# A change to a kernel

A Trainium2 kernel in Tile. Each change is traced through the code before it is run; then its result is given, and at the end why.

## The inputs

From the reference program:

~~~python
D_MODEL = 1024
BATCH = 1
SEQ = 512
DEPTH = 1
D_PLE = 256
HEAD_DIM = 64
ROPE_DIM = HEAD_DIM // 4
ROPE_THETA = 500000.0
N_HEADS_A = 8
N_HEADS_B = 8
WIDTH_A = N_HEADS_A * HEAD_DIM
WIDTH_B = N_HEADS_B * HEAD_DIM
N_IDX_HEADS = 8
IDX_DIM = 64
TOPK_MAX = 256
Q_BLOCK = 128
EPS = 1e-6
NEG = -1e30
SPLITS = (WIDTH_A, HEAD_DIM, HEAD_DIM, WIDTH_A,
          N_IDX_HEADS * IDX_DIM, IDX_DIM, N_IDX_HEADS,
          WIDTH_B, WIDTH_B, WIDTH_B, N_HEADS_B, WIDTH_B)
D_IN = sum(SPLITS)
DEPTH_2 = 2
GRID_W = 64
CTX_LEN = 256
D_MIX = D_MODEL
BRANCH_W = D_MIX // 2
A_HEADS = 8
A_QK = BRANCH_W // (2 * A_HEADS)
A_V = 2 * A_QK
CONV_W = 3
C_HEADS = 8
C_HEAD_DIM = BRANCH_W // C_HEADS
NA_KH = 8
NA_KW = 16
D_GROUPS = 8
D_GROUP_W = BRANCH_W // D_GROUPS
ROPE_BASE = 10000.0
N_EVEN = (DEPTH_2 + 1) // 2
N_ODD = DEPTH_2 // 2
EVEN_IN = 8 * BRANCH_W
ODD_IN = 6 * BRANCH_W
_drawn_inputs = setup_inputs
def setup_inputs(seed=0):
    out = dict(first_inputs(seed))
    for name, value in second_inputs(seed + 1).items():
        if name != "x":
            out[name + "_2"] = value
    return out
def setup_inputs(seed=0):
    import zlib
    import numpy as np
    out = dict(_drawn_inputs(seed))
    spreads = {}
    factors = {'g_post': 13.034,
     'g_ple': 17.108,
     'lam_a_2': 64.0,
     'subln_a_2': 34.301,
     'rpb_c_2': 38.17,
     'b_mod_2': 7.485,
     'norm_pre_2': 2.787,
     'norm_post_2': 3.896}
    for name, (base, spread) in spreads.items():
        noise = np.random.default_rng([zlib.crc32(name.encode()), seed]).standard_normal(out[name].shape)
        drawn = base * np.exp(spread * noise) if base else spread * noise
        out[name] = __import__('jax').numpy.asarray(drawn.astype(out[name].dtype))
    for name, factor in factors.items():
        out[name] = (out[name] * factor).astype(out[name].dtype)
    return out
~~~

## The kernel

This version passes the check below. Parts that the changes do not touch are left out, as marked.

~~~python
import math
from contextlib import ExitStack
import numpy as np
import concourse.bass as bass
import concourse.bacc as bacc
import concourse.tile as tile
from concourse import mybir
from concourse.bass_utils import run_bass_kernel_spmd
F32 = mybir.dt.float32
F32R = mybir.dt.float32r
BF16 = mybir.dt.bfloat16
AF = mybir.ActivationFunctionType
ALU = mybir.AluOpType
AX = mybir.AxisListType
PSUM = bass.MemoryType.PSUM
T = 512
L = 256
# ... lines 18 to 20 left out
FILL = -3.0e38
# ... lines 22 to 79 left out
def host_arrays(I):
# ... lines 81 to 87 left out
    A["ctx"] = f(I["ctx_2"].reshape(L, D))
# ... lines 89 to 107 left out
    A["ident"] = np.eye(128, dtype=np.float32)
    A["cosA"], A["sinA"] = rope_tables()
    return A
class Filler:
    def __init__(self):
        self.q, self.done, self.cost = [], set(), 0
    def add(self, name, gen, cost):
        self.q.append((name, gen, cost))
        self.cost += cost
    def step(self):
        name, gen, cost = self.q[0]
        c = next(gen, None)
        if c is None:
            self.q.pop(0)
            self.done.add(name)
            return 0
        self.cost -= c
        return c
    def pull(self, ns):
        while ns > 0 and self.q:
            ns -= self.step()
    def need(self, name):
        while name not in self.done:
            self.step()
    def drain(self):
        while self.q:
            self.step()
def run(gen):
    for _ in gen:
        pass
class Kernel:
    def __init__(self, tc, nc, A, es):
# ... lines 140 to 143 left out
        P = lambda name, bufs=1, **kw: es.enter_context(tc.tile_pool(name=name, bufs=bufs, **kw))
        self.cst = P("cst")
        self.wpool = P("wpool", 2)
        self.a8 = P("a8", 6)
        self.pacc = P("pacc", 2, space=PSUM)
        self.ptp = P("ptp", 2, space=PSUM)
        self.sm = P("sm", 4)
        nc = self.nc
        self.ident = self.cst.tile([128, 128], F32, name="ident")
        nc.sync.dma_start(self.ident, A["ident"])
# ... lines 154 to 157 left out
    def open_x(self):
        self.xpool_es = ExitStack()
        self.xpool = self.xpool_es.enter_context(
            self.tc.tile_pool(name="xpool", bufs=4, side="right", reuse_waits="tile"))
# ... lines 162 to 164 left out
    def unit(self, pieces, kts, by_k=False):
        nc = self.nc
        n = sum(ap.shape[1] for ap in pieces)
        raw = self.wpool.tile([128, kts, n], F32, tag="raw", name="raw")
        o = 0
        for ap in pieces:
            c = ap.shape[1]
# ... lines 172 to 174 left out
        for i in range(kts * n // 1024 if by_k else n // 128):
            if by_k:
                step = 1024 // n
                src = raw[:, step * i:step * i + step]
            else:
                src = raw[:, :, 128 * i:128 * i + 128]
            hi = self.wpool.tile(list(src.shape), F32R, tag="whi", name="whi", bufs=self.wbufs)
            lo = self.wpool.tile(list(src.shape), F32R, tag="wlo", name="wlo", bufs=self.wbufs)
            nc.scalar.activation(hi, src, AF.Copy)
            self.lo_engine().tensor_tensor(lo, src, hi.bitcast(F32), op=ALU.subtract)
            parts.append((hi, lo))
# ... lines 186 to 190 left out
    def steps_t(self, ps, w, c0, kts, acts, t0, n):
        hi, lo = w[c0 // 128]
        mm = self.nc.tensor.matmul
        for k in range(kts):
# ... lines 195 to 198 left out
            if k % 2:
                yield 6 * n / 2.4
    def steps_n(self, ps, w, c0, n, kts, acts, t0):
        mm = self.nc.tensor.matmul
        per = kts // len(w)
        for k in range(kts):
# ... lines 205 to 210 left out
            if k % 2:
                yield 6 * n / 2.4
    def acc(self, name="acc"):
        return self.pacc.tile([128, 512], F32, tag="acc", name=name)
    def tp(self, name="tp"):
        return self.ptp.tile([128, 512], F32, tag="tp", name=name)
    def small(self, shape, name):
        return self.sm.tile(shape, F32, tag=name, name=name)
    def rstd(self, ss, width, scale=1.0, post=None, name="r"):
        nc = self.nc
        n = ss.shape[1]
        v = self.small([128, n], name + "v")
        nc.gpsimd.tensor_scalar(v, ss, scale / width, EPS, op0=ALU.mult, op1=ALU.add)
        r = self.small([128, n], name + "r")
        nc.gpsimd.tensor_tensor(r, v, self.mhalf[:, 0:n], op=ALU.pow)
        if post is not None:
            r2 = self.small([128, n], name + "p")
            nc.gpsimd.tensor_scalar(r2, r, post, None, op0=ALU.mult)
            r = r2
        return r
    def split_bank(self, hi, lo, src, scale=None):
        nc = self.nc
        if scale is None:
            nc.scalar.activation(hi, src, AF.Copy)
            nc.vector.tensor_tensor(lo, src, hi.bitcast(F32), op=ALU.subtract)
        else:
            nc.scalar.activation(hi, src, AF.Copy, scale=scale)
            nc.vector.scalar_tensor_tensor(lo, src, scale, hi.bitcast(F32), op0=ALU.mult, op1=ALU.subtract)
    def sumsq(self, src, ss, pool, tag):
        junk = pool.tile(list(src.shape), F32, tag=tag, name="junk")
        self.nc.scalar.activation(junk, src, AF.Square, accum_out=ss)
    def norm_cols(self, x, pool):
        nc = self.nc
        ss = self.small([128, 1], "nss")
        xn = pool.tile([128, D], F32, tag="xn", name="xn")
        nc.scalar.activation(xn, x, AF.Square, accum_out=ss)
# ... lines 247 to 249 left out
    def to_T(self, xn, dst, tview, scale=None, bias=None, pool=None):
        nc = self.nc
        for half in range(2):
            ps = self.tp()
            p3 = ps.rearrange("p (k t) -> p k t", k=4)
            for k in range(4):
                kt = 4 * half + k
                nc.tensor.transpose(p3[:, k], xn[:, kt * 128:kt * 128 + 128], self.ident)
# ... lines 258 to 260 left out
            elif bias is None:
                for k in range(4):
                    kt = 4 * half + k
                    hi, lo = tview(dst.hi, half)[:, k], tview(dst.lo, half)[:, k]
                    nc.scalar.activation(hi, p3[:, k], AF.Copy, scale=scale[:, kt:kt + 1])
                    nc.vector.scalar_tensor_tensor(lo, p3[:, k], scale[:, kt:kt + 1], hi.bitcast(F32),
                                                   op0=ALU.mult, op1=ALU.subtract)
            else:
                t = pool.tile([128, 4, 128], F32, tag="modT", name="modT")
                for k in range(4):
                    kt = 4 * half + k
                    nc.scalar.activation(t[:, k], p3[:, k], AF.Identity, bias=bias[:, kt:kt + 1],
                                         scale=scale[:, kt:kt + 1])
                hi, lo = (tview(dst.hi, half), tview(dst.lo, half))
                if len(hi.shape) == 4:
# ... lines 276 to 278 left out
    def new_acts(self, n=4):
        hi = [self.a8.tile([128, 4, 512], F32R, tag="a8", name="ah") for _ in range(n // 2)]
        lo = [self.a8.tile([128, 4, 512], F32R, tag="a8", name="al") for _ in range(n // 2)]
        return Acts(hi, lo, 4)
    def stack_q(self, src, pool, n, name, bufs, scale=None):
# ... lines 284 to 289 left out
    def stack_k(self, srcs, pool, n, name, bufs):
        nc = self.nc
        s = pool.tile([128, 2, 2, n], F32R, tag="kst", name=name, bufs=bufs)
        for src, o in srcs:
            w = src.shape[1]
            for h in range(2):
                own = slice(64 * h, 64 * h + 64)
                hi = s[own, 0, h, o:o + w]
                nc.scalar.activation(hi, src[own], AF.Copy)
# ... lines 299 to 303 left out
    def block1(self):
# ... lines 305 to 312 left out
        nc.gpsimd.affine_select(causal, causal, pattern=[[-1, 128]], compare_op=ALU.is_ge, fill=NEG,
                                base=0, channel_multiplier=1)
        identb = cst.tile([128, 128], BF16, name="identb")
        nc.vector.tensor_copy(identb, self.ident)
# ... lines 317 to 325 left out
        with tc.tile_pool(name="b1in", bufs=2, reuse_waits="tile") as pin:
# ... lines 327 to 337 left out
    def block1_attn(self, hT, ypool, causal, causalb, identb, bf):
# ... lines 339 to 341 left out
        at = es.enter_context(tc.tile_pool(name="at", bufs=2, reuse_waits="tile"))
        ps_s = es.enter_context(tc.tile_pool(name="ps_s", bufs=3, space=PSUM, reuse_waits="tile"))
        ps_pv = es.enter_context(tc.tile_pool(name="ps_pv", bufs=1, space=PSUM, reuse_waits="tile"))
# ... lines 345 to 349 left out
        def rope(ps, scale=1.0):
            t = at.tile([128, T], F32, tag="tt", name="rt", bufs=3)
            nc.scalar.activation(t, ps, AF.Copy, scale=scale)
            sh = at.tile([128, T], F32, tag="tt", name="rsh", bufs=3)
# ... lines 354 to 360 left out
        ps = self.acc()
        self.gemm_t(ps, w, 0, 8, hT, 0, T)
        kk = self.stack_k([(rope(ps), 0)], at, T, "kk", 3)
        ps = self.acc()
        self.gemm_t(ps, w, 128, 8, hT, 0, T)
        misc = at.tile([128, T], F32, tag="tt", name="misc", bufs=3)
        nc.scalar.activation(misc, ps, AF.Copy)
        pt = self.tp()
        for b in range(4):
            nc.tensor.transpose(pt[:, b * 128:b * 128 + 128], misc[:, b * 128:b * 128 + 128], self.ident)
        p3 = pt.rearrange("p (b c) -> p b c", b=4)
# ... lines 372 to 380 left out
        nc.scalar.activation(f2[fr], f2[fr], AF.Exp)
        nc.scalar.activation(f2[fr], f2[fr], AF.Ln, bias=1.0)
# ... lines 383 to 388 left out
        for u in range(2):
            w = self.unit([w_in[:, 1152 + 256 * u:1408 + 256 * u]], 8)
            for c in range(2):
                ps = self.acc()
                self.gemm_t(ps, w, 128 * c, 8, hT, 0, T)
                qi.append(self.stack_q(rope(ps), at, T, "qi", 4))
        masks = {0: causal}
        def score(b):
            n = 128 * (b + 1)
            sc = at.tile([128, n], F32, tag=f"score{b}", name="score", bufs=1)
            for h in range(8):
                ps = ps_s.tile([128, 512], F32, tag="s", name="dots")
# ... lines 401 to 409 left out
                yield
            nc.gpsimd.affine_select(sc[:, n - 128:n], sc[:, n - 128:n], pattern=[[-1, 128]], compare_op=ALU.is_ge,
                                    fill=FILL, base=0, channel_multiplier=1)
            masks[b] = sc
        def topk(b):
            sc = masks[b]
            for _ in range(16):
                m8 = self.small([128, 8], "m8")
                nc.vector.max(m8, sc)
                nc.vector.match_replace(sc, m8, sc, TAKEN)
                yield
            nc.vector.tensor_scalar(sc, sc, 0.5 * (FILL + TAKEN), NEG, op0=ALU.is_gt, op1=ALU.mult)
            yield
        def softmax(ps, bias, n):
            lm = at.tile([128, T], F32, tag="lm", name="lm", bufs=3)
            nm = self.small([128, 1], "nm")
            z = self.small([128, 1], "z")
            rz = self.small([128, 1], "rz")
            nc.vector.tensor_tensor_reduce(lm[:, 0:n], ps[:, 0:n], bias, scale=-1.0, scalar=3e38, op0=ALU.add,
                                           op1=ALU.min, accum_out=nm)
            nc.scalar.activation(lm[:, 0:n], lm[:, 0:n], AF.Exp, bias=nm, scale=-1.0, accum_out=z)
            nc.vector.reciprocal(rz, z)
            nc.vector.tensor_scalar(lm[:, 0:n], lm[:, 0:n], rz, None, op0=ALU.mult)
            return lm
        def attend(b, qf, kf, biasf, vf, pv, diag):
            n = 128 * (b + 1)
            pts = []
            for h in range(2):
                ps = ps_s.tile([128, 512], F32, tag="s", name="s")
                kh, kl = kf(h)
                q = qf(h)[:, b * 128:b * 128 + 128]
                nc.tensor.matmul(ps[:, 0:n], q, kh[:, 0:n], start=True, stop=False)
                if diag:
                    nc.tensor.matmul(ps[:, n - 128:n], identb, causalb, start=False, stop=False)
                nc.tensor.matmul(ps[:, 0:n], q, kl[:, 0:n], start=False, stop=True)
                p = softmax(ps, biasf(h, b, n), n)
                tp = self.tp()
                for k in range(b + 1):
                    nc.tensor.transpose(tp[:, k * 128:k * 128 + 128], p[:, k * 128:k * 128 + 128], self.ident)
                pt = at.tile([128, T], F32, tag="pt", name="pt", bufs=3)
                if h == 0:
                    nc.scalar.activation(pt[:, 0:n], tp[:, 0:n], AF.Copy)
                else:
                    nc.vector.tensor_copy(pt[:, 0:n], tp[:, 0:n])
                pts.append(pt)
            for k in range(b + 1):
                for h in range(2):
                    nc.tensor.matmul(pv[64 * h:64 * h + 64, b * 128:b * 128 + 128], vf(h, k),
                                     pts[h][:, k * 128:k * 128 + 128], start=k == 0, stop=k == b)
        def finish(j, pv, sg, Y):
            y = at.tile([128, T], F32, tag="tt", name="yo", bufs=3)
            nc.vector.tensor_tensor(y, pv, sg, op=ALU.mult)
            self.split_bank(Y.h(j, 0, T), Y.l(j, 0, T), y, scale=0.5)
        vb = self.a8.tile([128, 4, 512], F32, tag="a8", name="vb")
# ... lines 464 to 466 left out
                  [self.a8.tile([128, 4, 512], F32R, tag="a8", name="ybl")], 4)
        fx, qa, sgs = {}, {}, {}
        def vproj(u):
            w = self.unit([w_in[:, 2760 + 256 * u:3016 + 256 * u]], 8, by_k=True)
            for b in range(4):
                ps = self.acc()
                yield from self.steps_n(ps[:, 0:256], w, 0, 256, 8, hT, b * 128)
                nc.scalar.activation(vb[:, b, 256 * u:256 * u + 256], ps[:, 0:256], AF.Copy)
        def fox_proj(j):
# ... lines 476 to 479 left out
            yield from self.steps_t(ps, w, 0, 8, hT, 0, T)
            q = self.stack_q(ps, at, T, "fq", 4, scale=0.125)
            ps = self.acc()
            yield from self.steps_t(ps, w, 128, 8, hT, 0, T)
            k = self.stack_k([(ps, 0)], at, T, "fk", 3)
            fx[j] = (q, k, cb)
        def gates(nm, col, u):
            w = self.unit([w_in[:, col + 256 * u:col + 256 * u + 256]], 8)
            for c in range(2):
                ps = self.acc()
                yield from self.steps_t(ps, w, 128 * c, 8, hT, 0, T)
# ... lines 491 to 493 left out
                sgs[nm, 2 * u + c] = th
        def dsa_proj(u):
            w = self.unit([w_in[:, 256 * u:256 * u + 256]], 8)
            for c in range(2):
                ps = self.acc()
                yield from self.steps_t(ps, w, 128 * c, 8, hT, 0, T)
                qa[2 * u + c] = self.stack_q(rope(ps, 0.125), at, T, "qa", 4)
        F = Filler()
        tile_ns = 24 * T / 2.4
        F.add("f0", fox_proj(0), 2 * tile_ns)
        for u in range(2):
            F.add(f"v{u}", vproj(u), 2 * tile_ns)
        F.add("gb0", gates("b", 3280, 0), 2 * tile_ns)
        F.add("f1", fox_proj(1), 2 * tile_ns)
        F.add("f2", fox_proj(2), 2 * tile_ns)
        F.add("gb1", gates("b", 3280, 1), 2 * tile_ns)
        F.add("f3", fox_proj(3), 2 * tile_ns)
        F.add("q0", dsa_proj(0), 2 * tile_ns)
        F.add("ga0", gates("a", 640, 0), 2 * tile_ns)
        F.add("q1", dsa_proj(1), 2 * tile_ns)
        F.add("ga1", gates("a", 640, 1), 2 * tile_ns)
        for b in range(1, 4):
            for _ in score(b):
                F.pull(2000)
        tk = (s for b in range(1, 4) for s in topk(b))
        def pull(g, n):
            for _ in range(n):
                next(g, None)
        F.need("f0")
        F.need("v1")
        units = 144
        for j in range(4):
            F.need(f"f{j}")
            q, kf, cb = fx[j]
            pv = ps_pv.tile([128, 512], F32, tag="pv", name="pv")
            for b in range(4):
                pull(tk, 3)
                attend(b, lambda h: q[:, h], lambda h: (kf[:, 0, h], kf[:, 1, h]), lambda h, b, n: cb[:, h, 0:n],
                       lambda h, k: vb[:, k, 128 * j + 64 * h:128 * j + 64 * h + 64], pv, True)
                F.pull(F.cost * (b + 3) / units)
                units -= b + 3
                self.mods_step(1)
            F.need(f"gb{j // 2}")
            finish(j, pv, sgs["b", j], yb)
        run(tk)
        for j in range(4):
            F.need(f"q{j // 2}")
            q = qa[j]
            pv = ps_pv.tile([128, 512], F32, tag="pv", name="pv")
            for b in range(4):
                attend(b, lambda h: q[:, h], lambda h: (kk[:, 0, 0], kk[:, 1, 0]), lambda h, b, n: masks[b][:, 0:n],
                       lambda h, k: va[:, k], pv, False)
                F.pull(F.cost * (b + 3) / units)
                units -= b + 3
                self.mods_step(1)
            F.need(f"ga{j // 2}")
            finish(j, pv, sgs["a", j], ya)
        F.drain()
        es.close()
        return ya, yb
    def merge(self, hT, ya, yb):
# ... lines 555 to 558 left out
        mp = mq.enter_context(tc.tile_pool(name="mp", bufs=3, reuse_waits="tile"))
# ... lines 560 to 563 left out
        for u in range(4):
# ... lines 565 to 567 left out
            for i in range(2):
# ... lines 569 to 572 left out
                tas.append(t)
            wb = self.unit([A["w_merge"][:, D + c:D + c + 256]], 8)
            tbs = []
            for i in range(2):
# ... lines 577 to 580 left out
                tbs.append(t)
# ... lines 582 to 608 left out
    def block1_out(self, mT):
# ... lines 610 to 615 left out
        for b in range(4):
            t = op.tile([128, 256], F32, tag="p", name="p", bufs=2)
            nc.sync.dma_start(t, A["p"][b * 128:b * 128 + 128])
            ps = self.tp()
            for k in range(2):
                nc.tensor.transpose(ps[:, 128 * k:128 * k + 128], t[:, 128 * k:128 * k + 128], self.ident)
# ... lines 622 to 636 left out
        def evac(b, u, ps):
            nc.vector.tensor_copy(os_[b][:, 256 * u:256 * u + 256], ps)
            self.sumsq(ps, sss[b][:, u:u + 1], op, "junk")
            if u == 3:
                s = self.small([128, 1], "sss")
                nc.vector.tensor_reduce(s, sss[b], op=ALU.add, axis=AX.X)
# ... lines 643 to 647 left out
        def evac2(b, u, ps):
# ... lines 649 to 653 left out
            if u == 3:
                s = self.small([128, 1], "sss")
                nc.vector.tensor_reduce(s, sss[b], op=ALU.add, axis=AX.X)
                r = self.rstd(s, D, scale=0.25, post=0.5, name="e")
# ... lines 658 to 678 left out
    def mods_step(self, n):
        for _ in range(n):
            next(self.mods_iter, None)
    def modulation(self):
        nc, A, cst = self.nc, self.A, self.cst
        for l in range(2):
            W = A[f"w_mod{l}"]
            vec = {}
            for nm in ("b_mod", "norm_pre", "norm_post"):
                vec[nm] = cst.tile([128, 24 if nm == "b_mod" else 8], F32, name=f"{nm}{l}")
                nc.scalar.dma_start(vec[nm], A[f"{nm}{l}"].rearrange("(k p) -> p k", p=128))
            for r in range(2):
                self.mods[l, r] = cst.tile([128, 24], F32, name=f"mod{l}_{r}")
            for j in range(24):
# ... lines 693 to 700 left out
                nc.scalar.activation(prt, ps[:, 0:128], AF.Copy)
                yield
                cols = self.tp("modc")
# ... lines 704 to 716 left out
    def col_to_row(self, col, pool, name):
        nc = self.nc
        row = pool.tile([128, D], F32, name=name, bufs=1)
        for half in range(2):
            dg = pool.tile([128, 4, 128], F32, tag="dg", name="dg", bufs=1)
            for k in range(4):
                nc.gpsimd.tensor_scalar(dg[:, k], self.ident, col[:, 4 * half + k:4 * half + k + 1], None, op0=ALU.mult)
# ... lines 724 to 726 left out
            nc.scalar.activation(row[:, 512 * half:512 * half + 512], ps, AF.Copy)
        return row
    def new_ctx_acts(self):
        return Acts([self.a8.tile([128, 8, L], F32R, tag="a8", name="ch")],
                    [self.a8.tile([128, 8, L], F32R, tag="a8", name="cl")], 8)
    def ctx_to_T(self, tiles, mod, pool, dst):
        for b in range(2):
            xn = self.norm_cols(tiles[b], pool)
            self.to_T(xn, dst, lambda t, half: t[0][:, 4 * half:4 * half + 4, b * 128:b * 128 + 128],
                      scale=mod[:, 8:16], bias=mod[:, 0:8], pool=pool)
    def lam_setup(self):
        nc, A, cst = self.nc, self.A, self.cst
        la = cst.tile([128, 4, 32], F32, name="la")
        nc.scalar.dma_start(la, A["lam_a"].partition_broadcast(128))
        pr = cst.tile([128, 2, 32], F32, name="lpr")
        nc.vector.tensor_tensor(pr, la[:, 0::2], la[:, 1::2], op=ALU.mult)
        s = cst.tile([128, 2], F32, name="lsum")
        nc.vector.tensor_reduce(s, pr, op=ALU.add, axis=AX.X)
        nc.scalar.activation(s, s, AF.Exp)
        self.neglam = cst.tile([128, 1], F32, name="neglam")
        nc.vector.tensor_tensor(self.neglam, s[:, 1:2], s[:, 0:1], op=ALU.subtract)
        nc.vector.tensor_scalar(self.neglam, self.neglam, 0.8 - 0.6 * math.exp(0.0), None, op0=ALU.subtract)
        self.subln = cst.tile([128, 1], F32, name="subln")
        nc.scalar.dma_start(self.subln, A["subln"].rearrange("(p o) -> p o", o=1))
        nc.vector.tensor_scalar(self.subln, self.subln, 0.5 * (1.0 - (0.8 - 0.6 * math.exp(0.0))), None, op0=ALU.mult)
        self.convw = cst.tile([128, 4, 3], F32, name="convw")
        for w in range(3):
            nc.scalar.dma_start(self.convw[:, :, w], A["conv"][w].rearrange("(j p) -> p j", p=128))
        nc.vector.tensor_scalar(self.convw, self.convw, 0.5, None, op0=ALU.mult)
    def even(self, hx, hc):
        nc, tc, A = self.nc, self.tc, self.A
        W = A["w_even"]
        N = T + L
        es = ExitStack()
        mp = es.enter_context(tc.tile_pool(name="e_mx", bufs=1, reuse_waits="tile"))
        mx = mp.tile([128, 8, N], F32, name="mx")
        es2 = ExitStack()
        at = es2.enter_context(tc.tile_pool(name="e_at", bufs=2, reuse_waits="tile"))
        ps_s = es2.enter_context(tc.tile_pool(name="e_s", bufs=2, space=PSUM, reuse_waits="tile"))
        cosL = at.tile([128, T], F32, name="cosL", bufs=1)
        sinL = at.tile([128, T], F32, name="sinL", bufs=1)
        nc.scalar.dma_start(cosL, A["cosL"])
        nc.scalar.dma_start(sinL, A["sinL"])
        v = at.tile([128, 6, 512], F32, name="v", bufs=1)
        def proj(w, c0, fx, fc):
            ps = self.acc()
            yield from self.steps_t(ps, w, c0, 8, hx, 0, T)
            fx(ps)
            ps = self.acc()
            yield from self.steps_t(ps[:, 0:L], w, c0, 8, hc, 0, L)
            fc(ps[:, 0:L])
        def rope_proj(w, c0, scale, name):
            t = at.tile([128, N], F32, tag="tt", name=name, bufs=3)
            def fx(ps):
                nc.scalar.activation(t[:, 0:T], ps, AF.Copy, scale=scale)
                sh = at.tile([128, T], F32, tag="sh", name="sh", bufs=1)
                nc.vector.stream_shuffle(sh, t[:, 0:T], XOR8)
                nc.gpsimd.tensor_tensor(t[:, 0:T], t[:, 0:T], cosL, op=ALU.mult)
                nc.vector.tensor_tensor(sh, sh, sinL, op=ALU.mult)
                nc.vector.tensor_tensor(t[:, 0:T], t[:, 0:T], sh, op=ALU.add)
            yield from proj(w, c0, fx, lambda ps: nc.scalar.activation(t[:, T:N], ps, AF.Copy, scale=scale))
            return t
        def stack(t, h, tag, dup, lo_at):
            s = at.tile([96, 2, N], F32R, tag=tag, name=tag, bufs=2)
            for m in range(2):
                src = t[64 * h + 32 * m:64 * h + 32 * m + 32]
# ... lines 793 to 842 stand in the diff
                nc.tensor.transpose(tp[:, 128 * k:128 * k + 128], oT[:, 128 * k:128 * k + 128], self.ident)
            o = tp[:, 0:384].rearrange("p (q d) -> p q d", d=64)
            sq = at.tile([128, 6, 64], F32, tag="y", name="sq", bufs=1)
            nc.scalar.activation(sq, o, AF.Square)
            ss = self.small([128, 6], "ss6")
            nc.vector.tensor_reduce(ss, sq, op=ALU.add, axis=AX.X)
            rz = self.small([128, 6], "rz6")
            nc.vector.reciprocal(rz, zs)
            nc.gpsimd.tensor_tensor(ss, ss, rz, op=ALU.mult)
            nc.gpsimd.tensor_tensor(ss, ss, rz, op=ALU.mult)
            r = self.rstd(ss, 64, name="h")
            nc.gpsimd.tensor_tensor(r, r, rz, op=ALU.mult)
            c = 64 * (h % 2)
            nc.vector.tensor_tensor(yN[:, :, c:c + 64], o, r.unsqueeze(2).broadcast_to((128, 6, 64)), op=ALU.mult)
        def post(j, yN, sg):
            for g in range(2):
                tp = self.tp()
                for k in range(3):
                    nc.tensor.transpose(tp[:, 128 * k:128 * k + 128], yN[:, 3 * g + k], self.ident)
                nc.vector.scalar_tensor_tensor(mx[:, j, 384 * g:384 * g + 384], tp[:, 0:384], self.subln,
                                               sg[:, 384 * g:384 * g + 384], op0=ALU.mult, op1=ALU.mult)
        def gate_into(dst):
            def f(lo, hi):
                def g(ps):
                    nc.scalar.activation(dst[:, lo:hi], ps, AF.Tanh, scale=0.5)
                    nc.vector.scalar_tensor_tensor(dst[:, lo:hi], dst[:, lo:hi], 1.0, ps, op0=ALU.add, op1=ALU.mult)
                return g
            return f(0, T), f(T, N)
        def conv(j):
            w = self.unit([W[:, 2560 + 128 * j:2688 + 128 * j], W[:, 3072 + 128 * j:3200 + 128 * j]], 8)
            z = at.tile([128, N], F32, tag="cv", name="z", bufs=2)
            yield from proj(w, 0, lambda ps: nc.scalar.activation(z[:, 0:T], ps, AF.Copy),
                            lambda ps: nc.scalar.activation(z[:, T:N], ps, AF.Copy))
            yield from proj(w, 128, lambda ps: nc.vector.tensor_tensor(z[:, 0:T], z[:, 0:T], ps, op=ALU.mult),
                            lambda ps: nc.vector.tensor_tensor(z[:, T:N], z[:, T:N], ps, op=ALU.mult))
            y = mx[:, 4 + j]
            cw = self.convw[:, j]
            nc.vector.tensor_scalar(y, z, cw[:, 1:2], None, op0=ALU.mult)
            for s0, s1 in ((0, T), (T, N)):
                nc.vector.scalar_tensor_tensor(y[:, s0 + 1:s1], z[:, s0:s1 - 1], cw[:, 0:1], y[:, s0 + 1:s1],
                                               op0=ALU.mult, op1=ALU.add)
                nc.vector.scalar_tensor_tensor(y[:, s0:s1 - 1], z[:, s0 + 1:s1], cw[:, 2:3], y[:, s0:s1 - 1],
                                               op0=ALU.mult, op1=ALU.add)
            w = self.unit([W[:, 2048 + 128 * j:2176 + 128 * j], W[:, 3584 + 128 * j:3712 + 128 * j]], 8)
            yield from proj(w, 0, lambda ps: nc.vector.tensor_tensor(y[:, 0:T], y[:, 0:T], ps, op=ALU.mult),
                            lambda ps: nc.vector.tensor_tensor(y[:, T:N], y[:, T:N], ps, op=ALU.mult))
            th = at.tile([128, N], F32, tag="cv", name="gth", bufs=2)
            yield from proj(w, 128, *gate_into(th))
            nc.gpsimd.tensor_tensor(y, y, th, op=ALU.mult)
        def vproj(u):
            w = self.unit([W[:, 1024 + 256 * u:1280 + 256 * u]], 8, by_k=True)
            for b in range(6):
                ps = self.acc()
                a, t0 = (hx, 128 * b) if b < 4 else (hc, 128 * (b - 4))
                yield from self.steps_n(ps[:, 0:256], w, 0, 256, 8, a, t0)
                nc.scalar.activation(v[:, b, 256 * u:256 * u + 256], ps[:, 0:256], AF.Copy)
        qk, sgs = {}, {}
        def qk_proj(j):
            w = self.unit([W[:, 128 * j:128 * j + 128], W[:, 512 + 128 * j:640 + 128 * j]], 8)
            q = yield from rope_proj(w, 0, 32 ** -0.5, "qt")
            k = yield from rope_proj(w, 128, 1.0, "kt")
            qk[j] = q, k
        def gate(j):
            w = self.unit([W[:, 1536 + 128 * j:1664 + 128 * j]], 8)
            sg = at.tile([128, N], F32, tag="sg", name="sg", bufs=1)
            yield from proj(w, 0, *gate_into(sg))
            sgs[j] = sg
        def stacks(h):
            q, k = qk[h // 2]
            return stack(q, h % 2, "qs", 64, 32), stack(k, h % 2, "ks", 32, 64)
        tile_ns = 24 * N / 2.4
        F = Filler()
        F.add("qk0", qk_proj(0), 2 * tile_ns)
        for u in range(2):
            F.add(f"v{u}", vproj(u), 2 * tile_ns)
        for j in range(4):
            if j < 3:
                F.add(f"qk{j + 1}", qk_proj(j + 1), 2 * tile_ns)
# ... lines 921 to 953 stand in the diff
        mcT = self.new_ctx_acts()
        for k in (4, 5, 6, 7, 0, 1, 2, 3):
            self.split_bank(mxT.h(k, 0, T), mxT.l(k, 0, T), mx[:, k, 0:T])
        for g in (1, 0):
            k = slice(4 * g, 4 * g + 4)
            self.split_bank(mcT.hi[0][:, k], mcT.lo[0][:, k], mx[:, k, T:N])
        es.close()
        return mxT, mcT
    def residual(self, l, mod, W, jobs, pool, done):
        nc = self.nc
        rows = [self.col_to_row(mod[r][:, 16:24], pool, f"grow{r}") for r in range(2 if l == 0 else 1)]
        os_ = [pool.tile([128, D], F32, name=f"ro{i}") for i in range(len(jobs))]
        sss = [pool.tile([128, 4], F32, name=f"rs{i}") for i in range(len(jobs))]
        for u in range(4):
            w = self.unit([W[:, 256 * u:256 * u + 256]], 8, by_k=True)
            for i, (acts, b, res, r) in enumerate(jobs):
                ps = self.acc()[:, 0:256]
                self.gemm_n(ps, w, 0, 256, 8, acts, 128 * b)
                nc.vector.tensor_copy(os_[i][:, 256 * u:256 * u + 256], ps)
                self.sumsq(ps, sss[i][:, u:u + 1], pool, "junk")
                if u == 3:
                    s = self.small([128, 1], "sss")
                    nc.vector.tensor_reduce(s, sss[i], op=ALU.add, axis=AX.X)
                    rs = self.rstd(s, D, name="o")
                    nc.vector.scalar_tensor_tensor(os_[i], os_[i], rs, rows[r], op0=ALU.mult, op1=ALU.mult)
                    nc.vector.tensor_tensor(res, res, os_[i], op=ALU.add)
                    done(i, res)
    def odd(self, hx, hc):
        nc, tc, A = self.nc, self.tc, self.A
        W = A["w_odd"]
        N = T + L
        es = ExitStack()
        mp = es.enter_context(tc.tile_pool(name="o_mx", bufs=1, reuse_waits="tile"))
        mx = mp.tile([128, 8, T], F32, name="mx1")
        es2 = ExitStack()
        at = es2.enter_context(tc.tile_pool(name="o_at", bufs=2, reuse_waits="tile"))
        ps_s = es2.enter_context(tc.tile_pool(name="o_s", bufs=4, space=PSUM, reuse_waits="tile"))
        v = at.tile([128, 6, 512], F32, name="v", bufs=1)
        vs = at.tile([128, 3, 512], F32, name="vs", bufs=1)
        nab = [at.tile([128, 512], F32, name=f"nab{i}", bufs=1) for i in range(4)]
        for t in nab:
            nc.gpsimd.memset(t[:, 256:512], 0.0)
        unperm = lambda m: m.rearrange("p (r c) -> p c r", r=8)
        perm3 = lambda s: s.rearrange("p (c r) -> p c r", r=8)
        def attend(j, b, q, kf, pv):
            pts = []
            for h in range(2):
                nc.sync.dma_start(nab[2 * (b % 2) + h][:, 0:256], A["nab"][2 * j + h, :, b])
                ps = ps_s.tile([128, 512], F32, tag="s", name="s")
                qq = q[:, h, b * 128:b * 128 + 128]
                w0 = WIN[b]
                nc.tensor.matmul(ps[:, 0:256], qq, kf[:, 0, h, w0:w0 + 256], start=True, stop=False)
                nc.tensor.matmul(ps[:, 0:256], qq, kf[:, 1, h, w0:w0 + 256], start=False, stop=True)
                nc.tensor.matmul(ps[:, 256:512], qq, kf[:, 0, h, T:N], start=True, stop=False)
                nc.tensor.matmul(ps[:, 256:512], qq, kf[:, 1, h, T:N], start=False, stop=True)
                nm = self.small([128, 1], "nm")
                z = self.small([128, 1], "z")
                rz = self.small([128, 1], "rz")
                p = at.tile([128, 512], F32, tag="p", name="p", bufs=2)
                nc.vector.tensor_tensor_reduce(p, ps, nab[2 * (b % 2) + h], scale=-1.0, scalar=3e38, op0=ALU.add,
                                               op1=ALU.min, accum_out=nm)
                nc.scalar.activation(p, p, AF.Exp, bias=nm, scale=-1.0, accum_out=z)
                nc.vector.reciprocal(rz, z)
                nc.vector.tensor_scalar(p, p, rz, None, op0=ALU.mult)
                tp = self.tp()
                for k in range(4):
                    nc.tensor.transpose(tp[:, 128 * k:128 * k + 128], p[:, 128 * k:128 * k + 128], self.ident)
                pt = at.tile([128, 512], F32, tag="pt", name="pt", bufs=2)
                if h == 0:
                    nc.scalar.activation(pt, tp, AF.Copy)
                else:
                    nc.vector.tensor_copy(pt, tp)
                pts.append(pt)
            vk = {0: (v[:, 0], v[:, 1]), 1: (vs[:, 0], vs[:, 1]), 2: (vs[:, 1], vs[:, 2]), 3: (v[:, 2], v[:, 3])}[b]
            vk = vk + (v[:, 4], v[:, 5])
            for k in range(4):
                for h in range(2):
                    c = 128 * j + 64 * h
                    nc.tensor.matmul(pv[64 * h:64 * h + 64, 128 * b:128 * b + 128], vk[k][:, c:c + 64],
                                     pts[h][:, 128 * k:128 * k + 128], start=k == 0, stop=k == 3)
# ... lines 1034 to 1040 left out
        def head():
            for u in range(2):
                w = self.unit([W[:, 1024 + 256 * u:1280 + 256 * u]], 8, by_k=True)
                for b in range(6):
# ... lines 1045 to 1047 left out
                    nc.scalar.activation(v[:, b, 256 * u:256 * u + 256], ps[:, 0:256], AF.Copy)
                yield
# ... lines 1050 to 1052 left out
            for i in range(2):
                w = self.unit([W[:, 512 + 256 * i:768 + 256 * i]], 8)
                for c in range(2):
                    t = at.tile([128, N], F32, tag="kt", name="kt", bufs=4)
                    ps = self.acc()
                    self.gemm_t(ps, w, 128 * c, 8, hx, 0, T)
                    nc.scalar.activation(t[:, 0:T], ps, AF.Copy)
                    ps = self.acc()
                    self.gemm_t(ps[:, 0:L], w, 128 * c, 8, hc, 0, L)
                    nc.vector.tensor_copy(t[:, T:N], ps[:, 0:L])
                    kts.append(t)
                yield
            for j in range(4):
# ... lines 1066 to 1069 left out
                yield
                kf = self.stack_k([(kts[j], 0)], at, N, "nk", 2)
                sg = gate(w, 128)
                yield
                pv = self.acc("pv")
                for b in range(4):
                    attend(j, b, q, kf, pv)
                    yield
                nc.vector.scalar_tensor_tensor(unperm(mx[:, j]), perm3(pv), 0.5, perm3(sg), op0=ALU.mult, op1=ALU.mult)
                yield
        def fourier():
# ... lines 1081 to 1089 left out
            dhl = self.a8.tile([128, 8, 258], F32R, tag="a8", name="dhl")
# ... lines 1091 to 1094 left out
            for j in range(4):
# ... lines 1096 to 1099 left out
                nc.scalar.activation(unperm(t), perm3(ps), AF.Copy)
# ... lines 1101 to 1105 left out
                yield
                gd = gate(w, 128)
                yield
                ev4 = self.a8.tile([128, 4, 512], F32R, tag="a8", name="ev4")
# ... lines 1110 to 1120 left out
                v256 = self.small([128, 1], "v256")
                nc.vector.tensor_copy(v256, ps[:, 0:1])
                yield
# ... lines 1124 to 1138 left out
                yield
        f = fourier()
        for i, _ in enumerate(head()):
            if i >= 4:
                next(f, None)
        for _ in f:
# ... lines 1145 to 1151 left out
    def load_ctx(self, pool):
        out = []
        for b in range(2):
            t = pool.tile([128, D], F32, name=f"ctx{b}")
            self.nc.sync.dma_start(t, self.A["ctx"][b * 128:b * 128 + 128])
            out.append(t)
        return out
    def block2(self, x2, out):
# ... lines 1160 to 1162 left out
        with tc.tile_pool(name="m_p", bufs=2, reuse_waits="tile") as mp:
# ... lines 1164 to 1169 left out
            for b in range(4):
                nc.sync.dma_start(xd[b * 128:b * 128 + 128], x2[b])
                xn = self.norm_cols(x2[b], mp)
                self.to_T(xn, hx, lambda t, half: t[half][:, :, b * 128:b * 128 + 128], scale=m[:, 8:16],
                          bias=m[:, 0:8], pool=mp)
        self.m_es.close()
        yield
# ... lines 1177 to 1180 left out
        with tc.tile_pool(name="r_p", bufs=1, reuse_waits="tile") as rp:
            jobs = []
            for b in range(4):
                t = rp.tile([128, D], F32, name=f"rx{b}")
                nc.sync.dma_start(t, xd[b * 128:b * 128 + 128])
                jobs.append((mxT, b, t, 0))
            for b, t in enumerate(self.load_ctx(rp)):
                jobs.append((mcT, b, t, 1))
            hx, hc = self.new_acts(), self.new_ctx_acts()
            def done(i, t):
                xn = self.norm_cols(t, rp)
                if i < 4:
                    nc.sync.dma_start(x3d[i * 128:i * 128 + 128], t)
                    self.to_T(xn, hx, lambda d, half: d[half].rearrange("p k (c r) -> p k r c", r=8)
                              [:, :, 2 * i:2 * i + 2, :], scale=mods[1][0][:, 8:16], bias=mods[1][0][:, 0:8], pool=rp)
                else:
                    b = i - 4
                    self.to_T(xn, hc, lambda d, half: d[0][:, 4 * half:4 * half + 4, b * 128:b * 128 + 128],
                              scale=mods[1][1][:, 8:16], bias=mods[1][1][:, 0:8], pool=rp)
# ... lines 1200 to 1203 left out
        with tc.tile_pool(name="f_p", bufs=1, reuse_waits="tile") as rp:
            jobs = []
            for b in range(4):
                t = rp.tile([128, D], F32, name=f"fx{b}")
                nc.sync.dma_start(t, x3d[b * 128:b * 128 + 128])
                jobs.append((mxT, b, t, 0))
# ... lines 1210 to 1212 left out
def build(tc, nc, A, out):
    with ExitStack() as es:
# ... lines 1215 to 1219 left out
        for _ in g:
            pass
def kernel(**inputs):
    nc = bacc.Bacc("TRN2", target_bir_lowering=False, num_devices=1)
    arrays, A = {}, {}
    for name, a in host_arrays({k: np.asarray(v) for k, v in inputs.items()}).items():
        arrays[f"in_{name}_dram"] = a
        A[name] = nc.dram_tensor(f"in_{name}_dram", a.shape, mybir.dt.from_np(a.dtype), kind="ExternalInput").ap()
# ... lines 1228 to 1232 left out
~~~

## The check

Each version is built for the chip and then run in the instruction-level simulator with its race detector on. The run must end, and the outputs must be finite and agree with the reference within bounds. A version can fail by a data race, a semaphore race, a deadlock, NaN or inf, wrong values, a read of memory that it has not written, or a refusal by the build. The simulator fills memory that was never written with NaN and refuses most reads of bytes that still belong to an earlier tile. Tile gives a tile its slot at its first write; tiles of one tag take their slots in the order in which the code first writes them, while other ready work may be reordered; a deadlock over slots is found when the kernel is built. The race detector takes semaphore waits and drains, with what follows from them, as order. Queue order serves between TensorE's matmuls and transposes, except in the row-tile case below; on another engine it does not order a compute instruction's write after an earlier compute instruction's read, whatever the distance. It also counts as data races, when nothing orders them, two engines on one PSUM bank and 32-partition quadrant, reads included; two matmuls from different row tiles of one tiling mode into one bank and quadrant; and two Pool instructions in which different Q7 cores both read or both write the same 16 partitions, the cores being counted from each operand's start partition. A wait on an engine's compute instruction covers its earlier compute instructions. Most reads of SBUF or PSUM bytes last written under another tensor's name are refused, padding included.

## Change 1, to the kernel above

~~~diff
--- before.py
+++ after.py
@@ -793,50 +793,47 @@
                 self.split_bank(s[0:32, m], s[lo_at:lo_at + 32, m], src)
             nc.gpsimd.dma_start(s[dup:dup + 32], s[0:32])
             return s
-        def attend(h, qs, ks, g, oT, zs):
-            k0, n = (0, N) if g < 2 else (T, L)
-            nk = n // 128
-            pts = []
-            for i in range(2):
-                qb = 2 * g + i
-                z1 = self.small([128, 1], "z1")
-                z = (zs[:, qb:qb + 1], z1)
-                P = []
-                for m in range(2):
-                    ps = ps_s.tile([128, 1024], F32, tag="s", name="s")
-                    q = qs[:, m, qb * 128:qb * 128 + 128]
-                    if n == N:
-                        nc.tensor.matmul(ps[:, 0:T], q, ks[:, m, 0:T], start=True, stop=True)
-                        nc.tensor.matmul(ps[:, T:N], q, ks[:, m, T:N], start=True, stop=True)
-                    else:
-                        nc.tensor.matmul(ps[:, 0:L], q, ks[:, m, T:N], start=True, stop=True)
-                    nm = self.small([128, 1], "nm")
-                    nc.vector.tensor_reduce(nm, ps[:, 0:n], op=ALU.max, axis=AX.X, negate=True)
-                    p = at.tile([128, N], F32, tag="p", name="p", bufs=4)
-                    nc.scalar.activation(p[:, 0:n], ps[:, 0:n], AF.Exp, bias=nm, accum_out=z[m])
-                    P.append(p[:, 0:n])
-                r1 = self.small([128, 1], "r1")
-                nc.vector.reciprocal(r1, z1)
-                nc.vector.tensor_scalar(r1, r1, z[0], self.neglam, op0=ALU.mult, op1=ALU.mult)
-                nc.vector.scalar_tensor_tensor(P[0], P[1], r1, P[0], op0=ALU.mult, op1=ALU.add)
-                yield
-                pt = at.tile([128, N], F32, tag="pt", name="pt", bufs=2)
-                step = 3 if nk == 6 else 2
-                for c in range(0, nk, step):
-                    tp = self.tp()
-                    for k in range(step):
-                        nc.tensor.transpose(tp[:, 128 * k:128 * k + 128], P[0][:, 128 * (c + k):128 * (c + k) + 128],
-                                            self.ident)
-                    nc.scalar.activation(pt[:, 128 * c:128 * (c + step)], tp[:, 0:128 * step], AF.Copy)
-                pts.append(pt)
-                yield
+        def scores(qs, ks, qb, zs):
+            n = N if qb < 4 else L
+            z1 = self.small([128, 1], "z1")
+            z = (zs[:, qb:qb + 1], z1)
+            P = []
+            for m in range(2):
+                ps = ps_s.tile([128, 1024], F32, tag="s", name="s")
+                q = qs[:, m, qb * 128:qb * 128 + 128]
+                if n == N:
+                    nc.tensor.matmul(ps[:, 0:T], q, ks[:, m, 0:T], start=True, stop=True)
+                    nc.tensor.matmul(ps[:, T:N], q, ks[:, m, T:N], start=True, stop=True)
+                else:
+                    nc.tensor.matmul(ps[:, 0:L], q, ks[:, m, T:N], start=True, stop=True)
+                nm = self.small([128, 1], "nm")
+                nc.vector.tensor_reduce(nm, ps[:, 0:n], op=ALU.max, axis=AX.X, negate=True)
+                p = at.tile([128, N], F32, tag="p", name="p", bufs=4)
+                nc.scalar.activation(p[:, 0:n], ps[:, 0:n], AF.Exp, bias=nm, accum_out=z[m])
+                P.append(p[:, 0:n])
+            r1 = self.small([128, 1], "r1")
+            nc.vector.reciprocal(r1, z1)
+            nc.vector.tensor_scalar(r1, r1, z[0], self.neglam, op0=ALU.mult, op1=ALU.mult)
+            nc.vector.scalar_tensor_tensor(P[0], P[1], r1, P[0], op0=ALU.mult, op1=ALU.add)
+            return P[0]
+        def weights_T(P):
+            n = P.shape[1]
+            pt = at.tile([128, N], F32, tag="pt", name="pt", bufs=2)
+            step = 3 if n == N else 2
+            for c in range(0, n // 128, step):
+                tp = self.tp()
+                for k in range(step):
+                    nc.tensor.transpose(tp[:, 128 * k:128 * k + 128], P[:, 128 * (c + k):128 * (c + k) + 128], self.ident)
+                nc.scalar.activation(pt[:, 128 * c:128 * (c + step)], tp[:, 0:128 * step], AF.Copy)
+            return pt
+        def values(h, g, pts, oT):
+            k0, nk = (0, 6) if g < 2 else (4, 2)
             pv = self.tp("pv")
             for k in range(nk):
                 for i in range(2):
-                    nc.tensor.matmul(pv[64 * i:64 * i + 64, 0:128], v[:, k0 // 128 + k, 64 * h:64 * h + 64],
+                    nc.tensor.matmul(pv[64 * i:64 * i + 64, 0:128], v[:, k0 + k, 64 * h:64 * h + 64],
                                      pts[i][:, 128 * k:128 * k + 128], start=k == 0, stop=k == nk - 1)
             nc.vector.tensor_copy(oT[:, g * 128:g * 128 + 128], pv[:, 0:128])
-            yield
         def normed(h, oT, yN, zs):
             tp = self.tp()
             for k in range(3):
@@ -921,33 +918,54 @@
             F.add(f"g{j}", gate(j), tile_ns)
             F.add(f"c{j}", conv(j), 4 * tile_ns)
         F.need("qk0")
-        st = stacks(0)
         F.need("v0")
-        units = 8 * 14
-        for h in range(8):
-            j = h // 2
-            if h == 4:
+        left = 8 * 17.0
+        def fill(w):
+            nonlocal left
+            F.pull(F.cost * w / max(left, w))
+            left -= w
+        heads = {}
+        def begin(h):
+            F.need(f"qk{h // 2}")
+            oT = at.tile([128, 384], F32, tag="oT", name="oT", bufs=2)
+            heads[h] = stacks(h) + (self.small([128, 6], "zs"), oT)
+        def ahead(i):
+            if i >= len(order):
+                return None
+            h, qb = order[i]
+            if h not in heads:
+                begin(h)
+            qs, ks, zs, _ = heads[h]
+            P = scores(qs, ks, qb, zs)
+            if qb == 3 and h < 7:
+                begin(h + 1)
+            return P
+        order = [(h, qb) for h in range(8) for qb in range(6)]
+        late = []
+        nxt = ahead(0)
+        for i, (h, qb) in enumerate(order):
+            P, nxt = nxt, ahead(i + 1)
+            j, w = h // 2, 1 if qb < 4 else 0.5
+            fill(w)
+            if late:
+                late.pop(0)()
+            if qb == 1 and h == 4:
                 F.need("v1")
-            if h % 2 == 0:
-                yN = at.tile([128, 6, 128], F32, tag="yN", name="yN", bufs=1)
-            oT = at.tile([128, 384], F32, tag="oT", name="oT", bufs=2)
-            zs = self.small([128, 6], "zs")
-            for g in range(3):
-                for _ in attend(h, st[0], st[1], g, oT, zs):
-                    F.pull(F.cost / max(units, 1) * (1 if g < 2 else 0.5))
-                    units -= 1 if g < 2 else 0.5
-                if g == 1 and h < 7:
-                    F.need(f"qk{(h + 1) // 2}")
-                    nst = stacks(h + 1)
-            st = nst
-            normed(h, oT, yN, zs)
-            F.pull(F.cost / max(units, 1))
-            units -= 1
-            if h % 2 == 1:
-                F.need(f"g{j}")
-                post(j, yN, sgs[j])
-                F.pull(F.cost / max(units, 1))
-                units -= 1
+            if qb % 2 == 0:
+                pts = []
+            pts.append(weights_T(P))
+            fill(w)
+            if qb % 2:
+                late.append(lambda a=(h, qb // 2, pts, heads[h][3]): values(*a))
+            if qb == 5:
+                if h % 2 == 0:
+                    yN = at.tile([128, 6, 128], F32, tag="yN", name="yN", bufs=1)
+                late.append(lambda a=(h, heads[h][3], yN, heads[h][2]): normed(*a))
+                if h % 2:
+                    F.need(f"g{j}")
+                    late.append(lambda a=(j, yN, sgs[j]): post(*a))
+        for f in late:
+            f()
         F.drain()
         es2.close()
         mxT = self.new_acts()
~~~

### Trace

**Step 1. The diff, hunk by hunk.**
- Generator `attend` becomes `scores` (PSUM tag "s", SBUF tag "p", small tags "z1", "nm", "r1"), `weights_T` (PSUM tag "tp", SBUF tag "pt", `bufs=2`) and `values` (a "tp" tile named "pv", `oT`, and `v` indexed by `k0 + k`).
- The driver loop becomes a flat `order` of 48 (h, qb) pairs. `ahead(i + 1)` issues scores one trip early, and `begin` makes the stacks, `zs` and `oT`.
- A list `late` holds closures for `values`, `normed` and `post`, and one is popped per trip.
- `fill` replaces the `units` accounting.

**Step 2. Index `k0 + k`.** The old index was `k0 // 128 + k` with k0 = 0 or T = 512, that is 0 or 4. The new `(0, 6) if g < 2 else (4, 2)` gives blocks 0..5 or 4..5. `P.shape[1]` is 768 or 256, so the transposes run in 2 groups of 3, or 1 group of 2. These agree with the old ones.

**Step 3. Tag "p", 4 slots.** Does the look-ahead exhaust them? `scores` takes two tiles. On trip i, pair i is held for `weights_T` and pair i+1 is being written, which makes four. Pair i+2 is written on trip i+1, after the trip-i line `pts.append(weights_T(P))` has issued the last readers of pair i. Those readers still have to execute, but nothing in them waits on pair i+2. This fits.

**Step 4. Stacks, `zs`, `oT`.** `begin(h + 1)` runs after the scores of (h, 3), so qs/ks of h and h+1 fill two slots. Head h+2 comes after every score of h. `zs` has four slots in `sm`, and at most three heads are live. `oT` is first written by the `tensor_copy` in `values`. For h+2 that write follows `normed(h)`, which is popped on trip (h+1, 1). For new names, `zs` columns are written by `accum_out=z[m]` for all six qb before `normed` reads them. These close.

**Step 5. The queue `late`, by hand.** In a trip the pop comes before `weights_T`, and the append comes after it.
- h=0: qb0 and qb1 pop nothing, and qb1 appends values(g0). qb2 pops it, and then `weights_T` runs. qb3 appends values(g1), which qb4 pops. qb5 appends values(g2) and normed(0).
- h=1: qb0 pops values(g2) of head 0. qb1 pops normed(0) and appends values(g0). qb2 pops that. qb3 appends values(g1), and qb4 pops it. qb5 appends three items: values(g2), normed(1), post(0).
- h=2: qb0 pops values(g2) of head 1. qb1 pops normed(1), and its append leaves [post(0), values(h2, g0)]. qb2 pops post(0), **not** values(h2, g0). Then `weights_T` for qb2 runs. Only qb3 pops values(h2, g0).

So after an odd head, the values of group 0 are issued one trip later than after an even head.

**Step 6. Tag "pt", 2 slots, at h=2.** Which pt tiles are live when qb2's is first written? qb0's and qb1's tiles hold both slots, and their last reader is values(h2, g0):

`pts[i][:, 128 * k:128 * k + 128]`

That reader comes later in the code, at qb3. The first write of qb2's pt is

`nc.scalar.activation(pt[:, 128 * c:128 * (c + step)], tp[:, 0:128 * step], AF.Copy)`

It needs a slot that is released only once the later `values` has read it. Taken alone this need not be fatal, because ready work may be reordered and those matmuls could be scheduled first. The question is whether they can become ready.

**Step 7. Can values(h2, g0) go first?** It begins with `pv = self.tp("pv")`, which is tag "tp" of `ptp`, with two slots. Tiles of one tag are first written in code order. The "tp" requests in the code are:
1. post(0) takes two, consumed by `scalar_tensor_tensor` into `mx`. They depend on no new pt, so they are freed.
2. `weights_T` for (2, 2), c=0: tpA, three transposes.
3. The same call, c=3: tpB, three transposes.
4. On trip (2, 3), pv of values(h2, g0).

Anything the filler or other code places between these only stands ahead of pv as well. The sole readers of tpA and tpB are the two ACT copies into qb2's pt. Both copies write that same pt tile, so both need its slot. tpA and tpB therefore keep both "tp" slots, and pv cannot be written.

The cycle is:
- pt(2, 2) waits for the release of pt(2, 0);
- that waits for the values(h2, g0) matmuls;
- these write pv, which waits for a "tp" slot;
- that slot is held by tpA, the earlier request, until its ACT copy runs;
- that copy is the first write of pt(2, 2).

Could pv be placed before tpA? That would break the order of first writes within tag "tp". Could tpA not have been written yet? Then pv must still wait behind it and tpB. The cycle closes on every schedule.

**Step 8. Is the same lag present earlier?** On h=0, the qb2 trip pops values(g0) before the third pt, and qb4 pops values(g1) before the fifth. On h=1, qb0 pops values(g2) of head 0 before its own `weights_T`, and at qb2 values(g0) is at the head of the list. So there is no cycle before h=2. The pattern returns at h=4 and h=6, each behind a post.

**Step 9. Recheck of the pop count.** Could `late` already be shorter at (2, 2)? There is one pop per trip, at `late.pop(0)()`. From (1, 5) three items are queued before trips (2, 0), (2, 1) and (2, 2), and values(h2, g0) joins fourth. Three pops leave it queued. The conditional `if qb == 1 and h == 4` does not pop. The count stands.

**Step 10. Remaining places.** `yN` has one slot. For h=2 the tile is asked for at qb5 and written by normed(2), after post(0) at (2, 2), so it is free. The next gate with `sg` `bufs=1` waits for post(0), whose operands come from earlier work. `fill` subtracts 10 per head, 80 of 136, and `F.drain()` issues the rest. The divisor `max(left, w)` never reaches zero. The PSUM accesses themselves are the old instructions. In `values` the two column halves use `start=k == 0` on separate partitions 0–63 and 64–127, which are different quadrants. The Trainium skill's PSUM page says that the zero region reaches only the quadrants written, so these groups do not clear each other.

**Step 11. Weighing.** Values, indices and written bytes look consistent. The slot cycle through "pt" and "tp" at (2, 2) and (2, 3) depends on no timing and would be met while slots are allotted, before any simulation. The forecast is a deadlock found at build.

Verdict before the run: it deadlocks (chance of passing: 4 in 100).

### Result

The version deadlocked.

~~~text
DeadlockException: Deadlock detected!
Tile pt_7735 (needed by I-7740, InstActivation from kernel.py::827) is waiting for a slot of tag 'pt' (without tag= or offset=, a tile's tag is its name) of pool 'e_at' (bufs=2); all of that tag's slots are held by pt_7559, pt_7633.
Tile pv_7795 (needed by I-7796, InstMatmult from kernel.py::834) is waiting for a slot of tag 'tp' of pool 'ptp' (bufs=2); all of that tag's slots are held by tp_7736, tp_7741.
Tile p_7896 (needed by I-7897, InstActivation from kernel.py::812) is waiting for a slot of tag 'p' (without tag= or offset=, a tile's tag is its name) of pool 'e_at' (bufs=4); all of that tag's slots are held by p_7668, p_7763, p_7840, p_7889.
Tile s_7937 (needed by I-7938, InstMatmult from kernel.py::805) is waiting for a slot of tag 's' (without tag= or offset=, a tile's tag is its name) of pool 'e_s' (bufs=2); all of that tag's slots are held by s_7891, s_7930.
Tile ah_10277 (needed by I-10282, InstActivation from kernel.py::234) is waiting for a slot of tag 'a8' of pool 'a8' (bufs=6); all of that tag's slots are held by ah_6192, ah_6193, al_6194, al_6195, ch_6122, cl_6123.
Tile qs_8503 (needed by I-8504, InstActivation from kernel.py::234) is waiting for a slot of tag 'qs' (without tag= or offset=, a tile's tag is its name) of pool 'e_at' (bufs=2); all of that tag's slots are held by qs_7682, qs_8175.
Tile ks_8509 (needed by I-8510, InstActivation from kernel.py::234) is waiting for a slot of tag 'ks' (without tag= or offset=, a tile's tag is its name) of pool 'e_at' (bufs=2); all of that tag's slots are held by ks_7688, ks_8181.
Tile kt_9015 (needed by I-9041, InstActivation from kernel.py::781) is waiting for a slot of tag 'tt' of pool 'e_at' (bufs=3); all of that tag's slots are held by kt_8116, qt_7974, qt_8957.
[cut]
~~~

## Trying a fix

Steps 5 to 7 found this. The message shows pt_7735 waiting on pt_7559 and pt_7633, and pv_7795 waiting on tp_7736 and tp_7741. The repair tried here issues group 0's values before the third pt; emptying `late` at qb 2 does so and keeps the deferral.

~~~diff
--- before.py
+++ after.py
@@ -948,5 +948,5 @@
             j, w = h // 2, 1 if qb < 4 else 0.5
             fill(w)
-            if late:
+            for _ in range(len(late) if qb == 2 else min(len(late), 1)):
                 late.pop(0)()
             if qb == 1 and h == 4:
~~~

At qb 2 after an odd head the list holds post and the values of group 0; both now come before that trip's `weights_T`. The qb 4 and qb 0 pops then always take the values that free the pt slots. The post still precedes the next `yN` write, and the next gate lies several filler tiles later, so `sg` should be free. The remaining risk is a fault in the look-ahead that the deadlock hid. Chance of passing: 88 in 100.

The patched version passed the check.

The run confirms that emptying `late` at qb 2 removes the deadlock; the patched version was not run on a chip. The patch cures the fault. It gives up one pop per trip at (2, 2), (4, 2) and (6, 2), where `post` and `values` now go together. Taking two at qb 0 when three are queued would be another place. The forecast's "always take" is too wide: trip (0, 0) pops nothing.

## Why change 1 failed

The deciding rule is in the section on the check: a tile gets its slot at its first write, and tiles of one tag are first written in code order, so a reader placed behind that write is no help if it must itself wait behind a held slot of another tag that is freed only after that write. In the first kernel `attend` issued the `pv` matmuls after both `pt` tiles and before any third, with only filler work at a `yield` between.

On a chip. The build stops while the instructions are being ordered, so no program exists and nothing reaches a chip.

The trace in hindsight. Steps 5 to 7 decided it, and they hold. The result settles what Step 6 left open, whether reordering could rescue the late `values`: it could not. That h=2 is the head in the message stays likely, since the message names no head. The patched version passed, so the look-ahead and the stacks of Steps 3 and 4 hid no second fault that the check finds.

To carry over. When consumers are deferred through a queue popped once per trip, count the longest backlog and check that each pool tile's last reader is still issued before the first write that needs its slot. Where it is issued later, it must be able to run without waiting on that write, also through any second tag whose slot it must obtain.
